# Timing of the accumulating weight DMAs in the feeder that prepares the Strassen weight forms

A Trainium2 kernel in Tile, reviewed for correctness before it was run.

## The reference

~~~python
import jax, jax.numpy as jnp
from jax import lax
import numpy as np
D_MODEL = 1024
BATCH = 1
SEQ = 1024
DEPTH = 2
D_INNER = 2 * D_MODEL
D_MLSTM = D_INNER // 2
D_RET = D_INNER - D_MLSTM
N_HEADS_MLSTM = 4
N_HEADS_RET = 4
HD_M = D_MLSTM // N_HEADS_MLSTM
HD_R = D_RET // N_HEADS_RET
CONV_K = 4
CHUNK = 64
EPS = 1e-6
ROPE_BASE = 10000.0
D_IN_PROJ = 5 * D_MLSTM + 2 * N_HEADS_MLSTM + 4 * D_RET
kernel_name = 'hybrid_mlstm_retention_parallel_heads'
def rmsnorm(x, g):
    xf = x.astype(jnp.float32)
    y = xf * lax.rsqrt(jnp.mean(xf * xf, axis=-1, keepdims=True) + EPS)
    return (y * g.astype(jnp.float32)).astype(x.dtype)
def head_layernorm(h, g, n_heads):
    B, S, W = h.shape
    hf = h.astype(jnp.float32).reshape(B, S, n_heads, W // n_heads)
    mu = jnp.mean(hf, axis=-1, keepdims=True)
    var = jnp.mean(jnp.square(hf - mu), axis=-1, keepdims=True)
    y = ((hf - mu) * lax.rsqrt(var + EPS)).reshape(B, S, W)
    return (y * g.astype(jnp.float32)).astype(h.dtype)
def causal_dwconv(x, w, b):
    S = x.shape[1]
    xp = jnp.pad(x, ((0, 0), (CONV_K - 1, 0), (0, 0)))
    y = xp[:, 0:S] * w[0]
    for t in range(1, CONV_K):
        y = y + xp[:, t:t + S] * w[t]
    return y + b
def split_cols(p):
    sizes = [D_MLSTM] * 5 + [N_HEADS_MLSTM] * 2 + [D_RET] * 4
    idx = np.cumsum(sizes)[:-1].tolist()
    return jnp.split(p, idx, axis=-1)
def to_chunks(t):
    B, S, H, d = t.shape
    return t.reshape(B, S // CHUNK, CHUNK, H, d).transpose(1, 0, 3, 2, 4)
def from_chunks(t):
    NC, B, H, L, d = t.shape
    return t.transpose(1, 0, 3, 2, 4).reshape(B, NC * L, H * d)
def gate_chunks(t):
    B, S, H = t.shape
    return t.reshape(B, S // CHUNK, CHUNK, H).transpose(1, 0, 3, 2)
def rotary(t, positions):
    d = t.shape[-1]
    inv_freq = 1.0 / (ROPE_BASE ** jnp.linspace(0.0, 1.0, d // 2, dtype=jnp.float32))
    ang = positions.astype(jnp.float32)[..., None] * inv_freq
    cos = jnp.cos(ang)[:, :, None, :].astype(t.dtype)
    sin = jnp.sin(ang)[:, :, None, :].astype(t.dtype)
    t1, t2 = jnp.split(t, 2, axis=-1)
    return jnp.concatenate([t1 * cos - t2 * sin, t2 * cos + t1 * sin], axis=-1)
def mlstm_chunkwise(q, k, v, i_pre, f_pre):
    B, S, H, d = q.shape
    k = k * (d ** -0.5)
    li = gate_chunks(i_pre.astype(jnp.float32))
    lf = gate_chunks(jax.nn.log_sigmoid(f_pre.astype(jnp.float32)))
    causal = jnp.tril(jnp.ones((CHUNK, CHUNK), dtype=bool))
    def step(carry, inp):
        C, n, m = carry
        qj, kj, vj, lij, lfj = inp
        b = jnp.cumsum(lfj, axis=-1)
        a = b + m[..., None]
        g = b[..., :, None] - b[..., None, :] + lij[..., None, :]
        g = jnp.where(causal, g, -jnp.inf)
        m_row = jnp.maximum(a, jnp.max(g, axis=-1))
        w_intra = jnp.exp(g - m_row[..., None])
        w_inter = jnp.exp(a - m_row)
        s = jnp.einsum('bhld,bhsd->bhls', qj, kj) * w_intra
        num = (jnp.einsum('bhls,bhsv->bhlv', s, vj)
               + w_inter[..., None] * jnp.einsum('bhvk,bhlk->bhlv', C, qj))
        den = jnp.sum(s, axis=-1) + w_inter * jnp.einsum('bhk,bhlk->bhl', n, qj)
        h = num / jnp.maximum(jnp.abs(den), jnp.exp(-m_row))[..., None]
        bL = b[..., -1]
        g_end = bL[..., None] - b + lij
        m_new = jnp.maximum(bL + m, jnp.max(g_end, axis=-1))
        w_end = jnp.exp(g_end - m_new[..., None])
        decay = jnp.exp(bL + m - m_new)
        C_new = decay[..., None, None] * C + jnp.einsum('bhs,bhsv,bhsk->bhvk', w_end, vj, kj)
        n_new = decay[..., None] * n + jnp.einsum('bhs,bhsk->bhk', w_end, kj)
        return (C_new, n_new, m_new), h.astype(q.dtype)
    init = (jnp.zeros((B, H, d, d), jnp.float32),
            jnp.zeros((B, H, d), jnp.float32),
            jnp.zeros((B, H), jnp.float32))
    _, hs = lax.scan(step, init, (to_chunks(q), to_chunks(k), to_chunks(v), li, lf))
    return from_chunks(hs)
def retention_chunkwise(q, k, v):
    B, S, H, d = q.shape
    k = k * (d ** -0.5)
    log_gamma = jnp.log(1.0 - 2.0 ** (-5.0 - jnp.arange(H, dtype=jnp.float32)))
    pos = jnp.arange(CHUNK, dtype=jnp.float32)
    diff = pos[:, None] - pos[None, :]
    Dmat = jnp.where(diff >= 0, jnp.exp(log_gamma[:, None, None] * jnp.maximum(diff, 0.0)), 0.0)
    xi = jnp.exp(log_gamma[:, None] * (pos + 1.0))
    zeta = jnp.exp(log_gamma[:, None] * (CHUNK - 1.0 - pos))
    g_chunk = jnp.exp(log_gamma * CHUNK)
    def step(R, inp):
        qj, kj, vj = inp
        s = jnp.einsum('bhld,bhsd->bhls', qj, kj) * Dmat
        o = (jnp.einsum('bhls,bhsv->bhlv', s, vj)
             + xi[..., None] * jnp.einsum('bhlk,bhkv->bhlv', qj, R))
        R_new = g_chunk[:, None, None] * R + jnp.einsum('bhsk,bhsv->bhkv', kj * zeta[..., None], vj)
        return R_new, o.astype(q.dtype)
    init = jnp.zeros((B, H, d, d), jnp.float32)
    _, os_ = lax.scan(step, init, (to_chunks(q), to_chunks(k), to_chunks(v)))
    return from_chunks(os_)
def setup_inputs(seed: int = 0) -> dict:
    key = jax.random.key(seed)
    ks = jax.random.split(key, 16)
    f32 = jnp.float32
    x = jax.random.normal(ks[0], (BATCH, SEQ, D_MODEL), f32)
    c = jax.random.normal(ks[1], (BATCH, D_MODEL), f32)
    offset = jax.random.randint(ks[2], (BATCH, 1), 0, 4096, dtype=jnp.int32)
    positions = offset + jnp.arange(SEQ, dtype=jnp.int32)[None, :]
    w_ada = jax.random.normal(ks[3], (DEPTH, D_MODEL, 3 * D_MODEL), f32) * (0.5 * D_MODEL ** -0.5)
    b_ada = jax.random.normal(ks[4], (DEPTH, 3 * D_MODEL), f32) * 0.02
    norm_g = 1.0 + 0.02 * jax.random.normal(ks[5], (DEPTH, D_MODEL), f32)
    w_in = jax.random.normal(ks[6], (DEPTH, D_MODEL, D_IN_PROJ), f32) * (D_MODEL ** -0.5)
    conv_w = jax.random.normal(ks[7], (DEPTH, CONV_K, 2 * D_MLSTM), f32) * (CONV_K ** -0.5)
    conv_b = jax.random.normal(ks[8], (DEPTH, 2 * D_MLSTM), f32) * 0.02
    b_igate = jax.random.normal(ks[9], (DEPTH, N_HEADS_MLSTM), f32) * 0.1
    b_fgate = (jnp.linspace(3.0, 6.0, N_HEADS_MLSTM, dtype=f32)[None, :]
               + 0.1 * jax.random.normal(ks[10], (DEPTH, N_HEADS_MLSTM), f32))
    gn_m = 1.0 + 0.02 * jax.random.normal(ks[11], (DEPTH, D_MLSTM), f32)
    gn_r = 1.0 + 0.02 * jax.random.normal(ks[12], (DEPTH, D_RET), f32)
    w_out = jax.random.normal(ks[13], (DEPTH, D_INNER, D_MODEL), f32) * (D_INNER ** -0.5)
    final_g = 1.0 + 0.02 * jax.random.normal(ks[14], (D_MODEL,), f32)
    return {'x': x, 'c': c, 'positions': positions, 'w_ada': w_ada, 'b_ada': b_ada,
            'norm_g': norm_g, 'w_in': w_in, 'conv_w': conv_w, 'conv_b': conv_b,
            'b_igate': b_igate, 'b_fgate': b_fgate, 'gn_m': gn_m, 'gn_r': gn_r,
            'w_out': w_out, 'final_g': final_g}
def reference(x, c, positions, w_ada, b_ada, norm_g, w_in, conv_w, conv_b,
              b_igate, b_fgate, gn_m, gn_r, w_out, final_g):
    B, S, _ = x.shape
    c_act = jax.nn.silu(c)
    for l in range(DEPTH):
        ada = c_act @ w_ada[l] + b_ada[l]
        shift, scale, gate = jnp.split(ada, 3, axis=-1)
        h = rmsnorm(x, norm_g[l]) * (1.0 + scale[:, None, :]) + shift[:, None, :]
        p = h @ w_in[l]
        mq, mk, mv, mo, mz, mi, mf, rq, rk, rv, rz = split_cols(p)
        qk = jax.nn.silu(causal_dwconv(jnp.concatenate([mq, mk], axis=-1), conv_w[l], conv_b[l]))
        mq_c, mk_c = jnp.split(qk, 2, axis=-1)
        cell = mlstm_chunkwise(mq_c.reshape(B, S, N_HEADS_MLSTM, HD_M),
                               mk_c.reshape(B, S, N_HEADS_MLSTM, HD_M),
                               mv.reshape(B, S, N_HEADS_MLSTM, HD_M),
                               mi + b_igate[l], mf + b_fgate[l])
        y_m = jax.nn.sigmoid(mo) * head_layernorm(cell, gn_m[l], N_HEADS_MLSTM) * jax.nn.silu(mz)
        rq_h = rotary(rq.reshape(B, S, N_HEADS_RET, HD_R), positions)
        rk_h = rotary(rk.reshape(B, S, N_HEADS_RET, HD_R), positions)
        ret = retention_chunkwise(rq_h, rk_h, rv.reshape(B, S, N_HEADS_RET, HD_R))
        y_r = head_layernorm(ret, gn_r[l], N_HEADS_RET) * jax.nn.silu(rz)
        y = jnp.concatenate([y_m, y_r], axis=-1) @ w_out[l]
        x = x + gate[:, None, :] * y
    return rmsnorm(x, final_g)
_drawn_inputs = setup_inputs
def setup_inputs(seed=0):
    import zlib
    import numpy as np
    out = dict(_drawn_inputs(seed))
    spreads = {}
    factors = {'norm_g': 6.316,
     'conv_b': 64.0,
     'b_igate': 200.0,
     'gn_m': 22.254,
     'gn_r': 8.0,
     'final_g': 24.489}
    for name, (base, spread) in spreads.items():
        noise = np.random.default_rng([zlib.crc32(name.encode()), seed]).standard_normal(out[name].shape)
        drawn = base * np.exp(spread * noise) if base else spread * noise
        out[name] = __import__('jax').numpy.asarray(drawn.astype(out[name].dtype))
    for name, factor in factors.items():
        out[name] = (out[name] * factor).astype(out[name].dtype)
    return out
~~~

## The kernel before

This version passed the check below.

Parts that the change does not touch are left out, as marked.

~~~python
import math
from contextlib import ExitStack
import numpy as np
import concourse.bass as bass
import concourse.tile as tile
from concourse import mybir
from concourse.masks import make_identity
from concourse._compat import with_exitstack
F32 = mybir.dt.float32
F32R = mybir.dt.float32r
I32 = mybir.dt.int32
AF = mybir.ActivationFunctionType
ALU = mybir.AluOpType
PSUM = bass.MemoryType.PSUM
DRAM = bass.MemoryType.DRAM
P = 128
D = 1024
T = 1024
DEPTH = 2
HD = 256
NH = 4
KT = D // P
HALF = 512
CH = 256
NCH = T // CH
EPS = 1e-6
OFF_MQ, OFF_MK, OFF_MV, OFF_MO, OFF_MZ, OFF_I = 0, 1024, 2048, 3072, 4096, 5120
OFF_RQ, OFF_RK, OFF_RV, OFF_RZ = 5128, 6152, 7176, 8200
MAG_Q = 1.5 * 2.0 ** 17
MAG_I = 1.5 * 2.0 ** 23
BIG = 1e30
NB = 59
NACC = 12
NW = 5
NR = 12
WHOLE = (0, 3)
# ... lines 37 to 40 left out
GAMMA = [1.0 - 2.0 ** (-5.0 - h) for h in range(NH)]
C_FREQ = 0
C_GS = 1
C_EPS = 9
C_KS = 17
N_CONST = 29
# ... lines 47 to 67 left out
def tile_hybrid_trunk(ctx, tc, x, xt, c, positions, w_ada, b_ada, norm_g, w_in, w_blk, w_val, conv_w, conv_b,
                      b_igate, b_fgate, gn_m, gn_r, w_out, final_g, consts, out):
    nc = tc.nc
    V, A, G, PE, Q = nc.vector, nc.scalar, nc.gpsimd, nc.tensor, nc.sync
    x = x[0]
    out = out[0]
    cst = ctx.enter_context(tc.tile_pool(name="cst", bufs=1))
    big = ctx.enter_context(tc.tile_pool(name="big", bufs=NB))
    wrk = ctx.enter_context(tc.tile_pool(name="wrk", bufs=2))
    dpool = ctx.enter_context(tc.tile_pool(name="dram", bufs=1, space=DRAM))
    pp = ctx.enter_context(tc.tile_pool(name="pp", bufs=4, space=PSUM))
    pa = ctx.enter_context(tc.tile_pool(name="pa", bufs=4, space=PSUM))
# ... lines 80 to 83 left out
    def bt(dt=F32, n=512):
        return big.tile([P, n], dt, tag="b", name=nm("b"))
    def wt(tag, n, bufs, dt=F32):
        t = wrk.tile([P, 516 if tag == "acc" else n], dt, tag=tag, bufs=bufs, name=nm(tag))
        return t[:, 0:n] if tag == "acc" else t
    def ps_a():
        return pa.tile([P, 512], F32, tag="a", name=nm("pa"))
    def ps_x():
        return pp.tile([P, 512], F32, tag="x", bufs=2, name=nm("px"))
    def ps_z():
        return pp.tile([P, 512], F32, tag="z", bufs=2, name=nm("pz"))
# ... lines 95 to 137 left out
    ident = cst.tile([P, P], F32, tag="ident", name="ident")
    make_identity(nc, ident)
    ones = cst.tile([P, 1], F32, tag="ones", name="ones")
    V.memset(ones, 1.0)
    mhalf = cst.tile([P, 4], F32, tag="mhalf", name="mhalf")
    V.memset(mhalf, -0.5)
    rmask = cst.tile([P, 384], F32, tag="rmask", name="rmask")
    V.memset(rmask, 1.0)
    ones_r = cst.tile([P, P], F32R, tag="ones_r", name="ones_r")
# ... lines 147 to 149 left out
    kc = cst.tile([P, N_CONST], F32, tag="kc", name="kc")
    Q.dma_start(kc, consts)
    xdr = [dpool.tile([D, HALF], F32, name=f"xdr{i}") for i in range(2)]
    ndr = [[[dpool.tile([8, 32, HALF], F32, name=f"ndr{l}_{h}_{i}") for i in range(2)] for h in range(8)]
           for l in range(DEPTH)]
    gdr = [[[[dpool.tile([P, HALF], F32, name=f"gdr{l}_{h}_{m}_{i}") for i in range(2)] for m in range(2)]
            for h in range(8)] for l in range(DEPTH)]
    kdr = [[[dpool.tile([HD, HALF], F32, name=f"kdr{l}_{h}_{i}") for i in range(2)] for h in range(8)]
           for l in range(DEPTH)]
    qdr, kfr = ([[[dpool.tile([HD, HALF], F32, name=f"{n}{l}_{h}_{i}") for i in range(2)] for h in range(8)]
                 for l in range(DEPTH)] for n in ("qdr", "kfr"))
    vdr = [[[dpool.tile([2 * CH, HD], F32, name=f"vdr{l}_{h}_{j}") for j in range(NCH)] for h in range(8)]
           for l in range(DEPTH)]
    gbd = [dpool.tile([P, HALF], F32, name=f"gbd{i}") for i in range(2)]
    mdr = [dpool.tile([NH, T], F32, name=f"mdr{l}") for l in range(DEPTH)]
    gtd = [dpool.tile([2, NH, T], F32, name=f"gtd{l}") for l in range(DEPTH)]
    ring = [cst.tile([P, 4 * 258], F32R, tag=f"ring{i}", name=f"ring{i}") for i in range(2)]
# ... lines 167 to 169 left out
    gsh = [cst.tile([P, 2, KT], F32, tag=f"gsh{l}", name=f"gsh{l}") for l in range(DEPTH)]
# ... lines 171 to 175 left out
    def load_head_rows(l):
# ... lines 177 to 181 left out
        bg = cst.tile([P, 1], F32, tag=f"bg{l}", name=f"bg{l}")
# ... lines 183 to 185 left out
    def ada_cols(l, rows):
        cl = cst.tile([P, P], F32, tag=f"cols{l}", name=f"cols{l}")
# ... lines 188 to 208 left out
    cact = cst.tile([P, KT], F32, tag="cact", name="cact")
    cth = cst.tile([P, KT], F32, tag="cth", name="cth")
# ... lines 211 to 362 left out
    rdr = [[dpool.tile([P, HALF], F32, name=f"rdr{i}{j}") for i in range(2)] for j in range(2)]
    def rotary_tables():
        V = Later()
# ... lines 366 to 419 left out
            for k in range(KT):
                mm3(pg[0:36, :], [w[:, k * 36:(k + 1) * 36] for w in wg], hT[k][half], k == 0, k == KT - 1)
            pgs.append(pg)
            yield
    def gate_chain(l, pgs, gt):
        V = Later()
        bg = cols[l][1]
        COL = wt("COL", 8 * 16, 1)
        C4 = COL.rearrange("p (t k h) -> p t k h", t=8, k=4)
        raw = wt("kc", 1024, 1)
        for half in range(2):
            for r in (0, 32):
                A.activation(raw[r:r + 4, half * HALF:(half + 1) * HALF], pgs[half][r:r + 4, :], AF.Identity,
                             bias=bg[r:r + 4, :])
        yield 2
        for i in range(2):
            Q.dma_start(gtd[l][i], raw[32 * i:32 * i + 4, :])
        one, two = (wt("q", 1024, 2) for _ in range(2))
        e, bq, br, fb, lfq, lir, tmp, small = (one[0:32, i * P:(i + 1) * P] for i in range(8))
        u, v, mx, s, li, liq = (two[0:32, i * P:(i + 1) * P] for i in range(6))
        lower, inc, exc, first = (small[:, i * 32:(i + 1) * 32] for i in range(4))
        carry = two[0:32, 6 * P:6 * P + 4]
        on = ones[0:32].to_broadcast([32, P])
        G.memset(lower, 1.0)
        l3 = lower.rearrange("p (h t) -> p h t", h=4)
        G.affine_select(l3, l3, [[-8, 4], [0, 8]], ALU.is_ge, 0.0, base=0, channel_multiplier=1)
        G.affine_select(lower, lower, [[1, 32]], ALU.is_ge, 0.0, base=-1, channel_multiplier=-1)
        nc.vector.memset(first, 1.0)
        nc.vector.memset(first.rearrange("p (h t) -> p h t", h=4)[:, :, 0:1], 0.0)
        nc.vector.memset(exc, 0.0)
        yield 4
        for i, t in enumerate((fb, li)):
            Q.dma_start(t, gtd[l][i].rearrange("h (b t) -> (h b) t", t=P))
        yield 4
        A.activation(e, fb, AF.Abs)
        A.activation(e, e, AF.Exp, scale=-1.0)
        A.activation(e, e, AF.Ln, bias=ones[0:32, 0:1])
        yield 3
        V.scalar_tensor_tensor(fb, fb, 0.0, e, ALU.min, ALU.subtract)
        V.tensor_scalar(lfq, fb, MAG_Q, -MAG_Q, ALU.add, ALU.add)
        V.tensor_tensor(fb, fb, lfq, ALU.subtract)
        V.tensor_tensor_scan(bq, on, lfq, 0.0, ALU.mult, ALU.add)
        V.tensor_tensor_scan(br, on, fb, 0.0, ALU.mult, ALU.add)
        V.tensor_scalar(liq, li, MAG_Q, -MAG_Q, ALU.add, ALU.add)
        V.tensor_tensor(lir, li, liq, ALU.subtract)
        yield 6
        pc = ps_a()
        for i, b in enumerate((bq, br)):
            PE.matmul(pc[0:32, i:i + 1], lower, b[:, P - 1:P], start=True, stop=True)
        V.tensor_copy(carry[:, 0:2], pc[0:32, 0:2])
        for i, b in enumerate((bq, br)):
            V.tensor_scalar(b, b, carry[:, i:i + 1], None, ALU.add)
        V.tensor_tensor(u, liq, bq, ALU.subtract)
        V.tensor_tensor_scan(mx, on, u, 0.0, ALU.mult, ALU.max)
        V.tensor_tensor(v, lir, br, ALU.subtract)
        yield 5
        pm = ps_a()
        PE.transpose(pm[0:1, 0:32], mx[:, P - 1:P], ident[0:32, 0:32])
        V.tensor_tensor_scan(inc[0:1], first[0:1], pm[0:1, 0:32], 0.0, ALU.mult, ALU.max)
        V.tensor_tensor(exc[0:1, 1:32], inc[0:1, 0:31], first[0:1, 1:32], ALU.mult)
        yield 5
        pb = ps_a()
        PE.matmul(pb[0:32, 0:1], exc[0:1, :], ones[0:1, 0:1], start=True, stop=True)
        V.tensor_copy(carry[:, 2:3], pb[0:32, 0:1])
        V.tensor_scalar(mx, mx, carry[:, 2:3], None, ALU.max)
        V.tensor_tensor(s, bq, mx, ALU.add)
        V.tensor_tensor(s, s, br, ALU.add)
        yield 2
        Q.dma_start(mdr[l].rearrange("h (b t) -> (h b) t", t=P), mx)
        yield 2
        pt = ps_a()
        for i, t in enumerate((u, v, mx, s)):
            PE.transpose(pt[:, i * 32:(i + 1) * 32], t, ident[0:32, 0:32])
        V.tensor_copy(C4, pt[:, 0:P].rearrange("p (k h t) -> p t k h", k=4, h=4))
        ME = wt("ME", 32, 1)
        M4 = ME.rearrange("p (h t) -> p h t", h=4)
        Q.dma_start(M4, mdr[l].rearrange("h (t c) -> h t c", c=P)[:, :, P - 1:P].rearrange("h t o -> o h t")
                    .to_broadcast([P, 4, 8]))
        eul = wt("eul", 64, 1)
        eul4 = eul.rearrange("p (h t o) -> p h t o", h=4, o=2)
        V.memset(eul, 0.0)
        A.activation(eul4[:, :, :, 0], C4[:, :, 1, :].rearrange("p t h -> p h t"), AF.Exp)
        em = wt("em", 32, 1)
        em3 = em.rearrange("p (h t) -> p h t", h=4)
        V.tensor_scalar(em3, C4[:, :, 3, :].rearrange("p t h -> p h t"), -1.0, math.log(64.0), ALU.mult, ALU.add)
        V.tensor_scalar(em, em, 87.0, None, ALU.min)
        A.activation(em, em, AF.Exp)
        wd = wt("wd", 64, 1)
        wi = wd[:, 0:24].rearrange("p (h t) -> p h t", h=4)
        we = wd[:, 24:48].rearrange("p (h t) -> p h t", h=4)
        dc = wd[:, 48:64].rearrange("p (h j) -> p h j", h=4)
        peak, low = (C4[:, :, i, :].rearrange("p t h -> p h t") for i in (2, 0))
        V.tensor_tensor(wi[:, :, 0:5], M4[:, :, 1:6], peak[:, :, 2:7], ALU.subtract)
        V.tensor_tensor(wi[:, :, 5:6], M4[:, :, 5:6], peak[:, :, 7:8], ALU.subtract)
        V.tensor_tensor(we[:, :, 0:1], low[:, :, 0:1], M4[:, :, 1:2], ALU.subtract)
        V.tensor_tensor(we[:, :, 1:6], low[:, :, 1:6], M4[:, :, 1:6], ALU.subtract)
        V.tensor_tensor(dc, M4[:, :, 1:5], M4[:, :, 2:6], ALU.subtract)
        A.activation(wd, wd, AF.Exp)
        V.tensor_tensor(we, we, eul4[:, :, 0:6, 0], ALU.mult)
        gt.update(C4=C4, eul4=eul4, em3=em3, wi=wi, we=we, dc=dc)
    def gate_z(src, g, sign=1.0):
        th = wt("acc", 512, NACC)
        A.activation(th, src, AF.Tanh, scale=0.5 * sign)
        V.scalar_tensor_tensor(g, th, 1.0, src, ALU.add, ALU.mult)
    def gate_o(src, g, store, sign=1.0):
        th = wt("acc", 512, NACC)
        A.activation(th, src, AF.Tanh, scale=0.5 * sign)
        V.scalar_tensor_tensor(g, th, 1.0, g, ALU.add, ALU.mult)
        late(Q.dma_start(store, g))
    def z_evac(res, m):
        def evac(half, pz):
            res[m][half] = wt("acc", 512, NACC)
            gate_z(pz, res[m][half])
        return evac
    def o_evac(res, m, store):
        def evac(half, po):
            gate_o(po, res[m][half], store[m][half])
        return evac
    def zcol(hg, m):
        return (OFF_MZ if hg < 4 else OFF_RZ) + (hg % 4) * HD + m * P
    def ocol(hg, m):
        return OFF_MO + hg * HD + m * P
    def build_forms(hT, F):
        F.update({"11": [hT[k][0] for k in range(4)], "21": [hT[k][0] for k in range(4, 8)],
             "22": [hT[k][1] for k in range(4, 8)], "U1": [], "U2": [], "U3": [], "U4": []})
        def whole(pair):
            t = wt("acc", 512, NACC)
            V.tensor_tensor(t, f(pair[0]), f(pair[1]), ALU.add)
            return t
        def keep(name, t):
            pair = (bt(F32R), bt(F32R))
            split_to(pair, t)
            F[name].append(pair)
        for k in range(4):
            u1, b12, b22 = whole(hT[k][0]), whole(hT[k][1]), whole(hT[k + 4][1])
            V.tensor_tensor(u1, u1, b12, ALU.subtract)
            u2 = wt("acc", 512, NACC)
            V.scalar_tensor_tensor(u2, u1, -1.0, b22, ALU.mult, ALU.subtract)
            keep("U2", u2)
            keep("U1", u1)
            V.tensor_tensor(b22, b22, b12, ALU.subtract)
            keep("U3", b22)
            yield 1
        yield 4
        for k in range(4):
            u2, u4 = whole(F["U2"][k]), whole(hT[k + 4][0])
            V.scalar_tensor_tensor(u4, u2, -1.0, u4, ALU.mult, ALU.subtract)
            keep("U4", u4)
            yield 1
    POOL_LOW = ("S1", "S3", "a22")
    PRODUCT = {"a11": ("X", "11"), "S1": ("Z", "U1"), "S2": ("X", "U2"), "a12": ("Y", "21"), "S4": ("Z", "22"),
               "S3": ("X", "U3"), "a22": ("X", "U4")}
    VNAMES = ("a12", "a11", "S2", "S1", "S3", "a22", "S4")
    def slot_order(kinds):
        slots, held = [], []
        for j, kind in enumerate(kinds):
            if kind == "v":
                slots += [(j, n, part) for n in VNAMES for part in range(2)]
                continue
            follow = j + 1 < len(kinds) and kinds[j + 1] != "v"
            slots += [(j, "a11", 0), (j, "S1", 0)] + held + [(j, "S2", 0), (j, "a12", 0)]
            slots += [(j, n, 0) for n in (("S4", "S3") if follow else ("S3", "S4", "a22"))]
            held = [(j, "a22", 0)] if follow else []
        return slots
    class Feeder:
        def __init__(self, now, jobs, slots):
            self.events, self.forms, self.now = [], {}, now
            at = [{} for _ in jobs]
            for t, (j, n, part) in enumerate(slots):
                at[j].setdefault(n, t)
            for j, add in enumerate(jobs):
                add(self, j, at[j])
            self.events.sort(key=lambda e: e[0])
            self.run()
        def run(self):
            while self.events and self.events[0][0] <= self.now:
                self.events.pop(0)[1]()
        def step(self):
            self.now += 1
            self.run()
        def take(self, j, n):
            return self.forms.pop((j, n))()
        def quad(self, blk, at, u):
            raw, r, h = {}, {}, {}
            a11, a12, a21, a22 = blk[0][0], blk[0][1], blk[1][0], blk[1][1]
            def ev(t, fn, *args):
                self.events.append((t, lambda: fn(*args)))
            def load(n, src):
                raw[n] = ring_load(src)
            def add(n, src):
                G.dma_start(raw[n], src, accum_op=ALU.add)
            def total(n, one, two):
                raw[n] = raw[one]
                V.tensor_tensor(raw[n], raw[one], raw[two], ALU.add)
            def hi(n):
                h[n] = high(raw[n])
            def lo(n, eng):
                r[n] = low(h[n], raw[n], eng)
            for n, one, two in (("S1", a21, a22), ("S3", a21, a11)):
                ev(at[n] - 8, load, n, one)
                ev(at[n] - 6, add, n, two)
            for n, src in (("a11", a11), ("a12", a12), ("a22", a22)):
                ev(at[n] - 7 + u, load, n, src)
            for n in at:
                if n not in ("S2", "S4"):
                    ev(at[n] - 4 + u, hi, n)
                    ev(at[n] - 2, lo, n, G if n in POOL_LOW else V)
            T2, T4 = at["S2"], at["S4"]
            ev(T2 - 4, total, "S2", "a11", "S1")
            if at["a12"] < T2:
                ev(T2 - 3, total, "S4", "a12", "S2")
            ev(T2 - 4 + u, hi, "S2")
            ev(T2 - 2 - (T4 - T2 < 3), lo, "S2", V)
            if at["a12"] > T2:
                ev(T4 - 3, total, "S4", "S2", "a12")
            ev(T4 - 4 + u, hi, "S4")
            ev(T4 - 2, lo, "S4", V)
            return r, h
    def pair_forms(l, cols2):
        def add(feed, j, at):
            blk = [[w_block(l, c, kh) for kh in range(2)] for c in cols2]
            r, h = feed.quad(blk, at, 1)
            feed.forms.update({(j, n): lambda n=n: tiles4(h[n], r[n]) for n in at})
        return add
    def vpair_forms(l, heads):
        def add(feed, j, at):
            got = [feed.quad([[w_val[l, h, kh * 2 + kp] for kh in range(2)] for h in heads], at, 2)
                   for kp in range(2)]
            feed.forms.update({(j, n): lambda n=n: [(h[n][:, a * HD:(a + 1) * HD], r[n][:, a * HD:(a + 1) * HD])
                                                    for r, h in got for a in range(2)] for n in at})
        return add
    def pair_product(F, done, loose=False, conv=False):
        bank, keep, full = {}, {}, {}
        def halo(n, pt):
            if conv:
                V.tensor_copy(full[n][:, 0:3], pt[:, HALF - 3:HALF])
        def product(n, part, w):
            b, form = PRODUCT[n]
            new = b not in bank
            if new:
                bank[b] = ps_x() if b == "X" else ps_z()
            for k in range(4):
                mm3(bank[b], w[k], F[form][k], new and k == 0, k == 3, b != "Y")
            with tc.high_priority():
                if n in ("a11", "S1", "S2"):
                    full[n] = wt("acc", 515, NACC)
                    keep[n] = full[n][:, 3:515]
                    A.copy(keep[n], bank[b])
                elif n == "a12":
                    c = keep["a11"] if loose else bank["Y"]
                    V.tensor_tensor(c, bank["Y"], keep["a11"], ALU.add)
                    halo("S2", c)
                    done(0, 0, c)
                elif n == "S3":
                    V.tensor_tensor(keep["S1"], bank["X"], keep["S1"], ALU.add)
                    done(1, 1, full["S1"] if conv else keep["S1"])
                elif n == "S4":
                    V.tensor_tensor(keep["S2"], bank["Z"], keep["S2"], ALU.add)
                    done(0, 1, full["S2"] if conv else keep["S2"])
                else:
                    halo("S1", bank["X"])
                    done(1, 0, bank["X"])
        return product
    def vpair_product(l, F, heads):
        banks, keeps = [{}, {}], [{}, {}]
        def store(part, i, half, src):
            vH, vL = (wt("acc", 512, NACC, F32R) for _ in range(2))
            A.activation(vH, src, AF.Copy, scale=-1.0 if i else 1.0)
            yield 1
            if i:
                V.scalar_tensor_tensor(vL, src, -1.0, f(vH), ALU.mult, ALU.subtract)
            else:
                V.tensor_tensor(vL, src, f(vH), ALU.subtract)
            yield 2
            dst = vdr[l][heads[i]][half * 2 + part].rearrange("(i t p) c -> i p t c", i=2, p=P)
            for o, v in zip(dst, (vH, vL)):
                late(Q.dma_start(o, f(v).rearrange("p (t c) -> p t c", t=2)))
        def product(n, part, w):
            b, form = PRODUCT[n]
            bank, keep = banks[part], keeps[part]
            new = b not in bank
            if new:
                bank[b] = ps_x() if b == "X" else ps_z()
            for t in range(2):
                ts = slice((2 * part + t) * P, (2 * part + t + 1) * P)
                for k in range(4):
                    h = F[form][k]
                    mm3(bank[b][:, t * HD:(t + 1) * HD], (h[0][:, ts], h[1][:, ts]), w[k],
                        new and k == t == 0, k == 3 and t == 1, b != "Y")
            if n == "a12":
                return
            with tc.high_priority():
                if n == "a11":
                    c = wt("acc", 512, NACC)
                    A.copy(c, bank["X"])
                    V.tensor_tensor(c, bank["Y"], c, ALU.add)
                    launch(store(part, 0, 0, c))
                elif n in ("S1", "S2"):
                    keep[n] = wt("acc", 512, NACC)
                    A.copy(keep[n], bank[b])
                elif n == "S3":
                    V.tensor_tensor(keep["S1"], bank["X"], keep["S1"], ALU.add)
                    launch(store(part, 1, 1, keep["S1"]))
                elif n == "S4":
                    V.tensor_tensor(keep["S2"], bank["Z"], keep["S2"], ALU.add)
                    launch(store(part, 0, 1, keep["S2"]))
                else:
                    launch(store(part, 1, 0, bank["X"]))
        return product
    def z_gate(src, g, sign, store=None):
        th = wt("acc", 512, NACC)
        A.activation(th, src, AF.Tanh, scale=0.5 * sign)
        yield 1
        V.scalar_tensor_tensor(g, th, 1.0, src, ALU.add, ALU.mult)
        if store is not None:
            yield 2
            late(Q.dma_start(store, g))
    def o_gate(src, g, store, sign, wait=0):
        th = wt("acc", 512, NACC)
        A.activation(th, src, AF.Tanh, scale=0.5 * sign)
        yield 1 + wait
        V.scalar_tensor_tensor(g, th, 1.0, g, ALU.add, ALU.mult)
        yield 2
        late(Q.dma_start(store, g))
    def z_done(store):
        def done(m, half, src):
            launch(z_gate(src, wt("acc", 512, NACC), -1.0 if m else 1.0, store[m][half]))
        return done
    def zo_done(store):
        g, got = {}, {}
        def done(o, half, src):
            got[o, half] = src
            if not o:
                g[half] = wt("acc", 512, NACC)
                launch(z_gate(src, g[half], 1.0))
            if (1 - o, half) in got:
                launch(o_gate(got[1, half], g[half], store[half], -1.0, 1 - o))
        return done
    def split_to(dst, src, eng=G):
        A.copy(dst[0], src)
        eng.tensor_tensor(dst[1], src, f(dst[0]), ALU.subtract)
    def conv_chain(l, hg, which, m, half, pt):
        cl = cols[l][0]
        ct = which * 8 + hg * 2 + m
        acc = wt("acc", 512, NACC)
        o = 3 * half
        A.activation(acc, pt[:, o:o + HALF], AF.Identity, bias=cl[:, 8 + ct:9 + ct], scale=cl[:, 72 + ct:73 + ct])
        yield 1
        for d in range(1, 4):
            wcol = cl[:, 24 + 16 * (3 - d) + ct:25 + 16 * (3 - d) + ct]
            e = 0 if half else d
            V.scalar_tensor_tensor(acc[:, e:], pt[:, o + e - d:o + HALF - d], wcol, acc[:, e:], ALU.mult, ALU.add)
        yield 1
        th = wt("acc", 512, NACC)
        A.activation(th, acc, AF.Tanh, scale=0.5)
        yield 1
        V.scalar_tensor_tensor(acc, th, 1.0, acc, ALU.add, ALU.mult)
        yield 1
        spill(acc, l, hg, which, m, half)
    def k_store(src, l, hg, m, half):
        zt = wt("acc", 512, NACC)
        n = HALF - half * CH
        a = n // P
        V.transpose(zt[:, 0:n].rearrange("p (b a c) -> p a b c", a=a, c=32),
                    src[:, 0:n].rearrange("p (a b c) -> p a b c", a=a, c=32))
        late(Q.dma_start(kdr[l][hg][half][m * P:(m + 1) * P, 0:n], zt[:, 0:n]))
    def k_load(l, hg, j):
        half = j // 2
        a = 2 if half else 4
        kr = wt("acc", 512, NACC)
        src = kdr[l][hg][half].rearrange("(b i) t -> i b t", i=32)
        for tb in range(4):
            o = tb * a * 32 + (j % 2) * 64
            Q.dma_start(kr[tb * 32:(tb + 1) * 32, :].rearrange("i (b c) -> i b c", c=64), src[:, :, o:o + 64])
        return kr
    def k_split(kr, hg, j, kt, gt):
        h, ml = hg % 4, hg < 4
        k3 = kr.rearrange("p (b t c) -> p t b c", t=2, c=32)
        kH, kL = bt(F32R), bt(F32R)
        kt[j] = (kH.rearrange("p (a b) -> p a b", a=2), kL.rearrange("p (a b) -> p a b", a=2))
        for tt in range(2):
            if ml:
                s = gt["we"][:, h, 2 * j + tt:2 * j + tt + 1]
            else:
                e = C_KS + 3 * h + (tt if j in WHOLE else 2)
                s = kc[:, e:e + 1]
            dH, dL = (x[:, tt, :].rearrange("p (b c) -> p b c", c=32) for x in kt[j])
            late(A.activation(dH, k3[:, tt], AF.Copy, scale=s))
            late(V.scalar_tensor_tensor(dL, k3[:, tt], s, f(dH), ALU.mult, ALU.subtract))
    def spill(src, l, hg, which, m, half):
        dst = (kfr if which else qdr)[l][hg][half].rearrange("(a p) t -> a p t", p=P)
        if which:
            k_store(src, l, hg, m, half)
        late(Q.dma_start(dst[m], src))
    def conv_done(l, hg, which):
        late_one = []
        def one(m, half, src, delay=0):
            launch(conv_chain(l, hg, which, m, half, src), delay)
        def done(m, half, src):
            if m and half:
                late_one.append(src)
# ... lines 821 to 825 left out
    def rot_done(l, hg, which, cosT, sinT):
        got = {}
        def chain(half):
            p0, n1 = got[0, half], got[1, half]
            for m, (one, two, op) in enumerate(((cosT, sinT, ALU.add), (sinT, cosT, ALU.subtract))):
                s, a = wt("acc", 512, NACC), wt("acc", 512, NACC)
                V.tensor_tensor(a, n1, two[half], ALU.mult)
                V.tensor_tensor(s, p0, one[half], ALU.mult)
                V.tensor_tensor(s, s, a, op)
# ... lines 835 to 849 left out
    TABLE = ("q0 k0 d0 t0", "", "v0", "Q0 K0 m0 d1", "s0 k1", "S0", "m1 q1 K1", "v1", "Q1", "V001 t1", "S1 k2 q2", "U01",
             "s1 d2 K2", "v2 Q2", "V10 U2 m2", "S2", "t2 d3", "V11 U3 k3", "s2 q3", "v3 K3", "Q3 m3", "V20 U4",
             "S3", "", "V21 U5", "", "", "", "V30", "V31", "")
    RELEASE = 22
    def attention(l, hg, gt):
        h, ml = hg % 4, hg < 4
        W = HD + 2 if ml else HD
# ... lines 857 to 1196 left out
    def new_ss():
        return cst.tile([P, 8], F32, tag="ss", bufs=2, name=nm("ss")).rearrange("p (a b) -> p a b", a=4)
    def row_rstd(ss, tag, rows=(0, 1, 2, 3)):
        n = len(rows)
        s = cst.tile([P, 4], F32, tag=tag, bufs=2, name=nm("s"))[:, 0:n]
        V.tensor_tensor(s, ss[:, rows[0]:rows[-1] + 1, 0], ss[:, rows[0]:rows[-1] + 1, 1], ALU.add)
        rs = cst.tile([P, 4], F32, tag=tag + "r", bufs=2, name=nm("rs"))
# ... lines 1204 to 1206 left out
    def norm_later(l, xn, sq, hT, half, keep, gaps):
# ... lines 1208 to 1211 left out
        s = cst.tile([P, 4], F32, tag="nrm", bufs=2, name=nm("s"))
        rs = cst.tile([P, 4], F32, tag="nrmr", bufs=2, name=nm("rs"))
# ... lines 1214 to 1223 left out
        R = bt()
# ... lines 1225 to 1244 left out
    def final_root(ss, tt):
        s, rs = (cst.tile([P, 4], F32, tag=t, bufs=2, name=nm(t))[:, 0:1] for t in ("nrm", "nrmr"))
# ... lines 1247 to 1292 left out
    for l in range(DEPTH):
# ... lines 1294 to 1408 left out
        F = {}
# ... lines 1410 to 1503 left out
_INS = ['x', 'xt', 'c', 'positions', 'w_ada', 'b_ada', 'norm_g', 'w_in', 'w_blk', 'w_val', 'conv_w', 'conv_b', 'b_igate', 'b_fgate',
        'gn_m', 'gn_r', 'w_out', 'final_g']
_OUTS = [((1, T, D), 'float32')]
def kernel(**inputs):
# ... lines 1508 to 1517 left out
    for name in _INS:
        a = _np.ascontiguousarray(laid[name] if name in laid else inputs[name])
        arrays[f"in_{name}_dram"] = a
        args.append(nc.dram_tensor(f"in_{name}_dram", a.shape, mybir.dt.from_np(a.dtype), kind="ExternalInput").ap())
    a = shape_constants()
    arrays["in_consts_dram"] = a
    args.append(nc.dram_tensor("in_consts_dram", a.shape, mybir.dt.from_np(a.dtype), kind="ExternalInput").ap())
    for i, (shape, dtype) in enumerate(_OUTS):
        dt = mybir.dt.from_np(_np.dtype(dtype))
        args.append(nc.dram_tensor(f"out_{i}_dram", shape, dt, kind="ExternalOutput").ap())
# ... lines 1528 to 1533 left out
~~~

## The change

The feeder builds the weight combinations S1 = a21 + a22 and S3 = a21 + a11 by loading one block and adding the other with an accumulating DMA from the GpSimd queue. The change issues that second DMA one slot later, three slots after the load instead of two. The first block then has landed by the time the accumulate is issued, so the GpSimd queue is held up less. The split into high and low parts still comes after the sum.

~~~diff
--- before.py
+++ after.py
@@ -616,9 +616,9 @@
             def lo(n, eng):
                 r[n] = low(h[n], raw[n], eng)
             for n, one, two in (("S1", a21, a22), ("S3", a21, a11)):
                 ev(at[n] - 8, load, n, one)
-                ev(at[n] - 6, add, n, two)
+                ev(at[n] - 5, add, n, two)
             for n, src in (("a11", a11), ("a12", a12), ("a22", a22)):
                 ev(at[n] - 7 + u, load, n, src)
             for n in at:
                 if n not in ("S2", "S4"):
~~~

## The check

The check is the build for the chip, then a run in the instruction-level simulator with its race detector on. The run must end, and the outputs must be finite and agree with the reference within bounds. The ways it can end:

A. it passes
B. a data race: two accesses to the same memory (SBUF, PSUM or DRAM) that nothing orders, a PSUM bank conflict among them
C. a semaphore race: a wait that different increments can meet, or an increment or clear that is not ordered with a wait and can change what the wait sees
D. deadlock or hang: instructions wait on each other for ever, whether the build finds the cycle, the simulator stops, or the run times out
E. NaN or inf turns up in an output or on the way
F. wrong values: finite, but they differ from the reference by more than the check allows
G. a read of memory that was never written or still holds another tile's data, or an access out of bounds
H. the build refuses the kernel: no space, an operand or instruction that the hardware rules do not allow, or a check of the builder such as low-precision accumulation
I. the chip stops the program with an error

## The review, before the run

**What moved.** In `quad`, `ev(at[n] - 5, add, n, two)` replaces `at[n] - 6` for S1 and S3. Events sit in one list sorted stably by `self.events.sort(key=lambda e: e[0])` and run in that order. Tile derives its dependencies from the order in which the code issues instructions. Any reader of `raw["S1"]` issued before the add therefore sees a21 alone, and the add is ordered after it as a write after a read. Each reader must be checked against the new time.

**Readers of raw S1 and S3.**
- `hi` runs at `at[n] - 4 + u`: at-3 for pairs (u=1), at-2 for value pairs (u=2). Both follow at-5. Safe.
- `lo` runs at at-2. Safe.
- `total("S2", "a11", "S1")` runs at `T2 - 4`, a time tied to S2's slot rather than S1's. Its order against the S1 add depends on the slot order of the job.
- S3 has no `total`, so its add is safe.

**Column pairs.** `slot_order` emits a11, S1, any held a22, then S2. Thus T2 ≥ at[S1]+1 and the total is at or after at[S1]-3, while the add is at at[S1]-5. Safe.

**Value pairs.** `VNAMES = ("a12", "a11", "S2", "S1", "S3", "a22", "S4")` has two parts each, and `setdefault` keeps the first slot. With base t:
- a12 = t, a11 = t+2, S2 = t+4, S1 = t+6, S3 = t+8, a22 = t+10, S4 = t+12.
- S1 load: t-2.
- S1 add: formerly t+6-6 = t, now t+6-5 = t+1.
- S2 total: T2-4 = t.

Before the change, add and total tied at t. The stable sort put the add first, because its loop is inserted earlier in `quad`. Now the total runs at t and the add at t+1. S2 becomes a11 + a21 with a22 missing.

Starting the Feeder at a later `now` does not help: `run()` pops events in sorted order, so the total still precedes the add.

**Propagation.** Here at["a12"] = t is less than T2, so `total("S4", "a12", "S2")` runs at T2-3 = t+1 on the bad raw S2. S4 lacks a22 too. S1 itself is complete when `hi` runs at t+4.

In `vpair_product`, S2 multiplies U2 = -(b11 - b12 + b22) into the X bank, and S4 multiplies form "22" into Z.
- Outputs (1,0) and (1,1) are off by a22·U2.
- Output (0,1) is off by a22·(U2 + b22) = a22·(b12 - b11), up to sign.
- Output (0,0) is right.

Each error sums 512 products of a weight with a combination of two or three activation blocks, against 1024 products in a true value. The error is about as large as the value. It hits three quarters of each head pair's value projections written to `vdr`, in both mLSTM and retention heads. Head layernorm only subtracts the mean and rescales, so it cannot hide this.

**Other suspicions.**
- Data race: load, total and accumulate touch the same tracked tile, so Tile orders the DMA accumulate after V's read. No unordered access is seen.
- In-place reuse: `raw["S2"] = raw["a11"]` is overwritten at t. a11's `hi` and `lo` also fall at t and are inserted earlier. `raw["S4"] = raw["a12"]` is overwritten at t+1, after a12's `lo` at t-2. Safe and unchanged.
- Slots and deadlock: the set of accessors and the order of `ring_load` calls are unchanged, and S1's buffer is released after `lo` at t+4 as before. No new cycle is seen.
- Uninitialised reads: the early total reads fully loaded a21 data, so there is no NaN fill and no stale tile.
- NaN or inf: only v is wrong. Gates, `den` and the maxima do not depend on v in that layer, and the norms keep magnitudes bounded.
- PSUM flags, shapes and engine choices are untouched.

The omitted code includes the Feeder's callers, but `vdr` is written in the shown code only by `vpair_product`, and `slot_order` has an explicit "v" branch. The value path therefore appears to be live.

**Least trust:** `ev(at[n] - 5, add, n, two)` against `ev(T2 - 4, total, "S2", "a11", "S1")` for value jobs.

A 2%, B 1%, C 0.5%, D 1%, E 0.5%, F 94%, G 0.5%, H 0.4%, I 0.1%

Forecast: F

## The result

The version gave wrong values.

~~~text
output 0 (1, 1024, 1024): relative error 1.059e+00 (under 2e-2 is asked for); farthest at (0, 1019, 99): 4.571955680847168 for -264.0452575683594
~~~

## The repair

A later version passed the same check. Against the failing version:

~~~diff
--- before.py
+++ after.py
@@ -610,20 +610,20 @@
                 G.dma_start(raw[n], src, accum_op=ALU.add)
             def total(n, one, two):
                 raw[n] = raw[one]
                 V.tensor_tensor(raw[n], raw[one], raw[two], ALU.add)
             def hi(n):
                 h[n] = high(raw[n])
             def lo(n, eng):
                 r[n] = low(h[n], raw[n], eng)
             for n, one, two in (("S1", a21, a22), ("S3", a21, a11)):
-                ev(at[n] - 8, load, n, one)
-                ev(at[n] - 5, add, n, two)
+                ev(at[n] - 9, load, n, one)
+                ev(at[n] - 6, add, n, two)
             for n, src in (("a11", a11), ("a12", a12), ("a22", a22)):
                 ev(at[n] - 7 + u, load, n, src)
             for n in at:
                 if n not in ("S2", "S4"):
                     ev(at[n] - 4 + u, hi, n)
                     ev(at[n] - 2, lo, n, G if n in POOL_LOW else V)
             T2, T4 = at["S2"], at["S4"]
             ev(T2 - 4, total, "S2", "a11", "S1")
             if at["a12"] < T2:
~~~

## Why

**The fault.** The changed line `ev(at[n] - 5, add, n, two)` moves the accumulating DMA that completes S1 past one reader. That reader is `ev(T2 - 4, total, "S2", "a11", "S1")`. Its time is counted from S2's slot, while the add's is counted from S1's. Which comes first therefore depends on the slot order of the job.

For a value pair, `VNAMES = ("a12", "a11", "S2", "S1", "S3", "a22", "S4")` puts S2 ahead of S1, with two slots per name. `setdefault` keeps the first. If a12 is at slot t, S2 is at t+4 and S1 at t+6. The events that touch `raw["S1"]` are then:

- load of a21: t-2;
- S2 total: t+4-4 = t;
- add of a22: t+6-5 = t+1, where before the change it was t+6-6 = t;
- `hi` and `lo` of S1: t+4.

Before the change the add and the total tied at t. The sort in `self.events.sort(key=lambda e: e[0])` is stable, and the loop that registers the add stands earlier in `quad`, so the add was issued first. After the change the total is issued first and reads a21 alone, giving S2 = a11 + a21 without a22. At t+1, `ev(T2 - 3, total, "S4", "a12", "S2")` builds S4 from that S2, so S4 lacks a22 as well.

Nothing else objects. Tile sees a read of the tile followed by a DMA that writes it, and orders the two as issued. The a21 bytes were written, so there is no NaN and no race.

**Arithmetic.** In `vpair_product`, U2 = -(b11 - b12 + b22) multiplies S2 into bank X. The outputs stored as (1,0) and (1,1) lose a22·U2. The output (0,1) also takes S4 through Z, and loses a22·(U2 + b22) = a22·(b12 - b11). Only (0,0) is whole. Each lost term sums 512 products against 1024 in the true value, so the error is of the order of the value itself. That agrees with the reported relative error of 1.059. One wrong output element does not show which head or block erred, because the values pass through later stages and a second layer.

Column pairs were not harmed. There S1 comes before S2, so the total is at or after at["S1"]-3 and the add is at at["S1"]-5. S3 has no `total`, and its `hi` and `lo` still follow its add.

**The repair.** `ev(at[n] - 6, add, n, two)` removes the fault. For value pairs the add is back at t, tied with the total and registered before it, so V reads the tile after the accumulate. This is a cure: S2 and S4 again hold all their terms. It leaves no slot of margin, since the order still rests on the tie and the stable sort.

`ev(at[n] - 9, load, n, one)` has no part in the cure, because the version before the change passed with the load at `at[n] - 8`. It keeps three slots between load and add. Moving the load alone, with the add left at -5, would leave the total ahead of the add (not run).

**Not settled.** No run shows S2 or `vdr` directly, and the callers of `Feeder` are among the lines left out. How the 1.059 divides between the heads and layers is not shown.

## On a chip

The chip would give the same kind of wrong values without any error, because the order of total and add is fixed when the kernel is built and its synchronisation would enforce that order. This rests on the code; no chip run is shown.

## The review in hindsight

The review was right in cause and letter. The deciding step was to list every reader of `raw["S1"]` and to notice that the S2 total runs at `T2 - 4`, "a time tied to S2's slot rather than S1's". It then put numbers to the slots of both kinds of job. The column order alone would have cleared the change; the value order, where S2 precedes S1, gives total at t and add at t+1. It also saw that the earlier version held only through a tie and the stable sort; the repair returns the add to `at[n] - 6` and so to the same tie. Its algebra for the lost a22 terms holds against `build_forms` and `vpair_product`. No real flaw was found in it.

## What to carry to other kernels

When a scheduled step is moved by even one slot, list every reader and writer of its buffer and compute their times for each kind of job, especially where the times are counted from different anchors. Look for ties that only a stable sort and the order of registration decide; such a pair has no margin. Automatic dependency tracking keeps the order in which the code issues accesses, so a reader issued before the accumulate that completes its input raises no race; here it showed up only as wrong values. To widen the gap between a load and an accumulate, moving the load earlier leaves the readers of the sum alone, but it holds the buffer for longer and can change the order in which loads take buffers, so that has to be checked as well.
